# A change to a kernel

A Trainium2 kernel in raw Bass. Each change is traced through the code before it is run; then its result is given, and at the end why.

## The inputs

From the reference program:

~~~python
D_MODEL = 1024
BATCH = 1
SEQ = 256
DEPTH = 2
N_MEM = 256
HEAD_DIM = 64
ROT_DIM = HEAD_DIM // 4
ROPE_THETA = 500000.0
MEM_HEADS = 4
MEM_WIDTH = MEM_HEADS * HEAD_DIM
MIX_WIDTH = D_MODEL
PRIMARY_WIDTH = MIX_WIDTH - MEM_WIDTH
NSA_HEADS = PRIMARY_WIDTH // HEAD_DIM
NSA_KV_GROUPS = 3
NSA_GROUP_SIZE = NSA_HEADS // NSA_KV_GROUPS
NSA_KV_WIDTH = NSA_KV_GROUPS * HEAD_DIM
CMP_BLOCK = 32
CMP_STRIDE = 16
CMP_HIDDEN = 256
SEL_BLOCK = 64
SEL_TOPK = 16
WINDOW = 512
Q_BLOCK = 64
NSA_IN = PRIMARY_WIDTH + 6 * NSA_KV_WIDTH + 3 * NSA_HEADS + MEM_WIDTH
RWKV_HEADS = PRIMARY_WIDTH // HEAD_DIM
DECAY_LORA = 64
AAA_LORA = 64
GATE_LORA = 128
RWKV_SHIFT_W = 3 * PRIMARY_WIDTH + DECAY_LORA + AAA_LORA + GATE_LORA
RWKV_IN = RWKV_SHIFT_W + MEM_WIDTH
RWKV_GN_EPS = HEAD_DIM * 1e-5
FFN_HIDDEN = ((8 * D_MODEL + 3 * 256 - 1) // (3 * 256)) * 256
NORM_EPS = 1e-6
NEG = -1e30
FORCE = 1e6
kernel_name = 'hybrid_nsa_rwkv7_memory_trunk'
~~~

The reference program's inputs, by name, type and shape:

~~~text
x: float32 [1, 256, 1024]
mem: float32 [1, 256, 1024]
positions: int32 [1, 256]
mem_norm_g: float32 [1024]
w_mem_kv: float32 [1024, 512]
pre_mix_g: float32 [2, 1024]
post_mix_g: float32 [2, 1024]
pre_ffn_g: float32 [2, 1024]
post_ffn_g: float32 [2, 1024]
w_out: float32 [2, 1024, 1024]
w_ffn_in: float32 [2, 1024, 5632]
w_ffn_out: float32 [2, 2816, 1024]
nsa_w_in: float32 [1, 1024, 2212]
nsa_gate_b: float32 [1, 36]
nsa_cmp_pos_k: float32 [1, 32, 64]
nsa_cmp_pos_v: float32 [1, 32, 64]
nsa_cmp_k_w1: float32 [1, 2048, 256]
nsa_cmp_k_w2: float32 [1, 256, 64]
nsa_cmp_v_w1: float32 [1, 2048, 256]
nsa_cmp_v_w2: float32 [1, 256, 64]
rwkv_w_in: float32 [1, 1024, 2816]
rwkv_mu: float32 [1, 2560]
rwkv_w0: float32 [1, 768]
rwkv_w2: float32 [1, 64, 768]
rwkv_a0: float32 [1, 768]
rwkv_a2: float32 [1, 64, 768]
rwkv_g2: float32 [1, 128, 768]
rwkv_k_k: float32 [1, 768]
rwkv_k_a: float32 [1, 768]
rwkv_r_k: float32 [1, 12, 64]
rwkv_ln_g: float32 [1, 768]
rwkv_ln_b: float32 [1, 768]
~~~

## The kernel

This version passes the check below. Parts that the changes do not touch are left out, as marked.

~~~python
from contextlib import ExitStack
import numpy as np
import concourse.bass as bass
from concourse import mybir
ALU = mybir.AluOpType
ACT = mybir.ActivationFunctionType
AX = mybir.AxisListType
F32 = mybir.dt.float32
F32R = mybir.dt.float32r
I32 = mybir.dt.int32
P = 128
D = 1024
SEQ = 256
TT = SEQ // P
KD = D // P
HD = 64
MEM_HEADS = 4
MEM_W = MEM_HEADS * HD
PRIM = D - MEM_W
HEADS = PRIM // HD
GROUPS = 3
KVW = GROUPS * HD
ROT = HD // 4
HALF = ROT // 2
ROPE_THETA = 500000.0
CMP_BLOCK = 32
CMP_STRIDE = 16
CMP_HIDDEN = 256
NCMP = (SEQ - CMP_BLOCK) // CMP_STRIDE + 1
CJ = CMP_BLOCK * HD // P
GATES = 3 * HEADS
LORA = 64
GLORA = 128
SHIFT_W = 3 * PRIM + 2 * LORA + GLORA
NSA_IN = PRIM + 6 * KVW + GATES + MEM_W
RWKV_IN = SHIFT_W + MEM_W
FFN = ((8 * D + 3 * 256 - 1) // (3 * 256)) * 256
FC = 256
NFC = FFN // FC
KF = FFN // P
FT = PRIM // P
EPS = 1e-6
GN_EPS = HD * 1e-5
NEG = -1e30
SCALE = float(HD) ** -0.5
KAPPA = float(np.exp(-0.5))
BLK = 16
O_KC, O_VC, O_KS, O_VS, O_KW, O_VW, O_G, O_MQ = (
    PRIM, PRIM + KVW, PRIM + 2 * KVW, PRIM + 3 * KVW, PRIM + 4 * KVW, PRIM + 5 * KVW,
    PRIM + 6 * KVW, PRIM + 6 * KVW + GATES)
A_MEMG, A_PREMIX, A_PREFFN, A_POSK, A_POSV = 0, 8, 24, 40, 56
NA = 72
B_MU, B_W0, B_A0, B_KK, B_KA, B_RK, B_LNG, B_LNB = 0, 20, 26, 32, 38, 44, 50, 56
NB = 62
MAGIC = 12582912.0
TURN = [6.28125, 2029.0 / 2**20, 2 * np.pi - 6.28125 - 2029.0 / 2**20]
RAW, SPL = 5, 3
SLOTS = 3
PIECE = 2048
def weight_pieces(w_mem_kv, nsa_w_in, w1k, w1v, w_out, w_ffn_in, w_ffn_out, rwkv_w_in):
    out, start = [], {}
    def kt_view(w):
        return w.rearrange("(k p) n -> p k n", p=P)
# ... lines 64 to 74 left out
    for layer in range(2):
# ... lines 76 to 90 left out
RWKV_ORDER = [9, 3, 4, 5, 0, 1, 2, 6, 7, 8, 10]
def trunk(nc, x, mem, positions, mem_norm_g, w_mem_kv, pre_mix_g, post_mix_g, pre_ffn_g, post_ffn_g,
# ... lines 93 to 95 left out
    pieces, first = weight_pieces(w_mem_kv, nsa_w_in[0], nsa_cmp_k_w1[0], nsa_cmp_v_w1[0], w_out,
                                  w_ffn_in, w_ffn_out, rwkv_w_in[0])
    NPIECES = len(pieces)
    with ExitStack() as ctx:
        ARENA = (nc.sbuf_base + 127) // 128 * 128
        ROOM = nc.sbuf_usable_end - ARENA
        base = [0]
        def at(offset, name, shape, dt=F32):
            n = 4 * int(np.prod(shape[1:]))
            assert offset + n <= ROOM, (name, offset, n)
            return nc.alloc_sbuf_tensor_at(name, shape, dt, offset=ARENA + offset)
        def put(name, shape, dt=F32):
            n = 4 * int(np.prod(shape[1:]))
            t = at(base[0], name, shape, dt)
            base[0] += (n + 31) // 32 * 32
            return t
        raw = put("w_raw", [P, RAW, PIECE])
        w_hi = put("w_hi", [P, SPL, PIECE], F32R)
        w_lo = put("w_lo", [P, SPL, PIECE], F32R)
        h = put("h", [P, TT, D])
        o_xh = base[0]
        xh = put("x_hi", [P, KD, SEQ], F32R)
        o_xl = base[0]
        xl = put("x_lo", [P, KD, SEQ], F32R)
        o_hn = base[0]
        hn = put("hn", [P, TT, D])
        gain = put("post_gain", [P, D])
        mkv = put("mem_kv", [P, TT, 2 * MEM_W])
        mkT = put("mem_kT", [P, 2, SEQ])
        mqT = put("mem_qT", [P, 2, SEQ])
# ... lines 126 to 142 left out
        PH = base[0]
# ... lines 144 to 155 left out
        KC = at(o, "cmp_inT", [P, 2 * GROUPS, SEQ])
        sc = at(o, "block_scores", [P, TT, HEADS, NCMP])
        o += 6144
        KB = CJ * GROUPS * NCMP
# ... lines 160 to 188 left out
        rtq = at(PH + 4 * TT * NSA_IN + 12288, "rope_tmp_q", [P, 4, TT, HEADS, HALF])
        hh = at(PH, "hidden_hi", [P, KF, SEQ], F32R)
        hl = at(PH + 4 * KF * SEQ, "hidden_lo", [P, KF, SEQ], F32R)
        o = PH + 8 * KF * SEQ
        sg = at(o, "silu", [P, 2, SEQ])
        hid = at(o + 2048, "hidden", [P, 2, SEQ])
        A6 = 4 * FT * SEQ
        C6 = 4 * FT * TT * (P + 1) + 16
        rT, k_T, aT, kkT, gT = (at(PH + A6 * i, n, [P, FT, SEQ]) for i, n in enumerate(
            ("rT", "kT_rwkv", "aT", "kkT", "out_gateT")))
        y_tok = at(PH + 3 * A6, "y_tok", [P, TT, PRIM])
        o = PH + 5 * A6
        o_v = o
# ... lines 202 to 220 left out
        lora = at(o_hn, "lora_w2_a2", [P, PRIM])
        wg = at(o_hn + 6144, "lora_in", [P, 2, SEQ])
        g2 = at(o_hn + 3072, "gate_w2", [P, PRIM])
        gsq = at(o_hn + 4096, "gn_squares", [P, PRIM])
        def pair_buffers(s):
            if s == 0:
                spots = [o_xh, o_xh + 2048, o_xh + 4096, o_xl, o_xl + 2048, o_xl + 4096, o_hn]
            else:
                spots = [o_v + 2048 * i for i in range(6)] + [o_hn + 2048]
            n = f"_{'ab'[s]}"
            half = spots[6]
            return dict(
                DA=at(spots[0], "D_Arb" + n, [P, 2, 2, P]), KR=at(spots[1], "Aak_Ark" + n, [P, 2, 2, P]),
                T=at(spots[2], "Dt_Et" + n, [P, 2, 2, P]), S2=at(spots[3], "pow2" + n, [P, 2, 2, P]),
                S4=at(spots[4], "pow4" + n, [P, 2, 2, P]),
                R=at(spots[5], "R" + n, [P, 2, P]), S8=at(half, "pow8" + n, [P, 2, P]),
                U=[at(half + 1024 + 512 * i, f"U{i}" + n, [P, 2, HD]) for i in range(2)])
        PB = [pair_buffers(s) for s in range(2)]
        sm1 = at(o_hn, "scores_1", [P, SLOTS, 2, SEQ])
        pT1 = at(o_xl, "probsT_1", [P, SLOTS, 4, P])
        SM, PT = [sm, sm1], [pT, pT1]
        psum = ctx.enter_context(nc.psum_tensor("ps", [P, 8, 512], F32))
        def sem(name):
            return ctx.enter_context(nc.semaphore(name))
        landed = [sem(f"w_landed{i}") for i in range(RAW)]
        hi_done = sem("w_hi_done")
        lo_done = sem("w_lo_done")
        used = sem("w_used")
# ... lines 249 to 270 left out
            sem("b_sc"), sem("b_sub"), sem("b_exp"), sem("b_p"), sem("b_tp"), sem("b_pt"))
        a_sc, a_max, a_exp, a_coef, a_p, a_tp, a_ptA, a_ptD, a_pv, a_hi, a_lo = (
            sem("a_sc"), sem("a_max"), sem("a_exp"), sem("a_coef"), sem("a_p"), sem("a_tp"), sem("a_ptA"),
            sem("a_ptD"), sem("a_pv"), sem("a_hi"), sem("a_lo"))
        p_acc, p_sq, p_tmp, p_rms, p_h = (
            sem("p_acc"), sem("p_sq"), sem("p_tmp"), sem("p_rms"), sem("p_h"))
        up_silu, up_mul, up_hi, up_lo = (
            sem("up_silu"), sem("up_mul"), sem("up_hi"), sem("up_lo"))
        in_lora, fm_out, shifted, shb_zero = sem("in_lora"), sem("fm_out"), sem("shifted"), sem("shift_zero")
        l_act, z_mm, a_mm, z_ev, a_ev = sem("lora_act"), sem("z_mm"), sem("a_mm"), sem("z_ev"), sem("a_ev")
        g_mm, g_ev, cs_ok, ex_ok = sem("g_mm"), sem("g_ev"), sem("sums_ok"), sem("exps_ok")
        kk_ok, sq_ok, ss_mm, ss_ev, ss_rt, kn_ok = (
            sem("kk_ok"), sem("sq_ok"), sem("ss_mm"), sem("ss_ev"), sem("ss_rt"), sem("kn_ok"))
        r_ok, rk_ok, bo_mm, bo_ev, bk_ok, ar_ok, tk_mm, tk_ev = (
# ... lines 285 to 294 left out
        def raw_view(i):
            src = pieces[i]
            return raw[:, i % RAW, 0:src.shape[1] * src.shape[2]].rearrange("p (k n) -> p k n", k=src.shape[1])
        def size(i):
            src = pieces[i]
            return src.shape[1] * src.shape[2]
        def kt_of(buf, i, k):
            src = pieces[i]
            n = src.shape[2]
            return buf[:, i % SPL, k * n:(k + 1) * n]
        land_value, count = [], [0] * RAW
        for i in range(NPIECES):
            count[i % RAW] += 16
            land_value.append(count[i % RAW])
        GEMM_ACC = [2, 3, 6, 7]
        NORM_COL = [A_MEMG, A_PREMIX, A_PREFFN, A_PREMIX + 8, A_PREFFN + 8]
        def rows(queue, dst, r, src):
            n = int(np.prod(src.shape)) // P
            v = src if len(src.shape) == 1 else src.rearrange("a b -> (a b)")
            queue.dma_start(dst[r:r + n, :], v.rearrange("(r p) -> r p", p=P)).then_inc(in_vec, 16)
        LOADS_A = [(rowsA, A_MEMG, mem_norm_g), (rowsA, A_PREMIX, pre_mix_g), (rowsA, A_PREFFN, pre_ffn_g),
                   (rowsA, A_POSK, nsa_cmp_pos_k[0]), (rowsA, A_POSV, nsa_cmp_pos_v[0])]
        LOADS_B = [(rowsB, B_MU, rwkv_mu[0]), (rowsB, B_W0, rwkv_w0[0]), (rowsB, B_A0, rwkv_a0[0]),
                   (rowsB, B_KK, rwkv_k_k[0]), (rowsB, B_KA, rwkv_k_a[0]), (rowsB, B_RK, rwkv_r_k[0]),
                   (rowsB, B_LNG, rwkv_ln_g[0]), (rowsB, B_LNB, rwkv_ln_b[0])]
        N_VEC = len(LOADS_A) + len(LOADS_B)
        @block.sync
        def _(sp):
            def load_piece(i):
                if i >= RAW:
                    sp.wait_ge(lo_done, i - RAW + 1)
                sp.dma_start(raw_view(i), pieces[i]).then_inc(landed[i % RAW], 16)
            sp.dma_start(hn[:], mem[0].rearrange("(t p) d -> p t d", p=P)).then_inc(in_mem, 16)
            for item in LOADS_B:
                rows(sp, *item)
# ... lines 330 to 338 left out
        def rows_of(head):
            return slice(HD * (head % 2), HD * (head % 2) + HD)
        nsa_units = [(f, e, t, "nsa") for f in range(FT) for e in range(2) for t in range(TT)]
        mem_units = [(f, e, t, "mem") for f in range(FT, KD) for e in range(2) for t in range(TT)]
        UNITS = [nsa_units + mem_units, mem_units]
        UBASE = [0, len(nsa_units + mem_units)]
        FBASE = [0, KD - FT]
        SC_BANK, PT_BANK = (0, 1, 4), (2, 3, 5)
        LAG_T, LAG_V = 3, 5
        def branches(unit):
            return (2, unit[2] + 1) if unit[3] == "nsa" else (1, TT)
        TURNS = ([("dup", j) for j in range(6)] + [("q", f) for f in range(FT)]
                 + [("dup", j) for j in range(6, 12)] + [("mq", 0), ("mq", 1), ("mk", 0), ("mk", 1)])
        NTURN = len(TURNS) // 2
        PE_STEPS = ["gram", "sq2", "r2", "sq4", "r3", "sq8", "j", "f", "z", "f2", "uj", "f4", "uf", "uf2", "uf4", "y", "s"]
        DVE_STEPS = ["Dt", "D", "Et", "K", "R2", "R3", "J", "Z", "U1", "U2", "U3", "U"]
        ACT_STEPS = ["S2", "S4", "S8", "F", "F2", "F4", "Y", "S"]
        NPAIR = FT // 2
        Y_BANK = (0, 1, 4)
        ROUNDS = TT * NPAIR
        DVE_AFTER = dict(zip(DVE_STEPS, ["gram"] * 4 + ["r2", "r3", "j", "z", "uj", "uf", "uf2", "uf4"]))
        ACT_AFTER = dict(zip(ACT_STEPS, ["sq2", "sq4", "sq8", "f", "f2", "f4", "y", "s"]))
        PE_AFTER = dict(zip(PE_STEPS, PE_STEPS))
        STAGGER = 0
        def in_turn(after):
            todo = [(len(PE_STEPS) * d + PE_STEPS.index(pe_step) + STAGGER * s, s, i, d, name)
                    for d in range(ROUNDS) for s in range(2) for i, (name, pe_step) in enumerate(after.items())
                    if d < NPAIR or pe_step != "s"]
            return [(d, s, name) for _, s, _, d, name in sorted(todo)]
        def normed_heads(d):
            t, c, k = d // NPAIR, 2 * P * (d % NPAIR), 4 * (d % NPAIR)
            return (y_tok[:, t, c:c + 2 * P].rearrange("p (h n) -> p h n", n=HD),
                    gsq[:, c:c + 2 * P].rearrange("p (h n) -> p h n", n=HD), [g[:, k:k + 4] for g in gst])
        def step(steps, d, name):
            last = 1 if steps[-1] in ("s", "S") else 0
            return len(steps) * d - last * max(0, d - NPAIR) + steps.index(name) + 1
        @block.gpsimd
        def _(pool):
            chain = [0]
            def link(ins):
                chain[0] += 1
                ins.then_inc(s_pool, 1)
                pool.wait_ge(s_pool, chain[0])
# ... lines 382 to 403 left out
            pool.affine_select(bc, bc, [[P, TT], [-CMP_STRIDE, NCMP]], ALU.is_ge, NEG,
                               base=1 - CMP_BLOCK, channel_multiplier=1).then_inc(consts, 1)
            link(pool.memset(rowok[:], 1.0))
            pool.affine_select(rowok[:], rowok[:], [[P, TT]], ALU.is_ge, 0.0, base=1 - CMP_BLOCK,
                               channel_multiplier=1).then_inc(consts, 1)
            def load_gain(m):
                if m:
                    pool.wait_ge(p_tmp, TT * m)
                g = (post_mix_g, post_ffn_g)[m % 2]
                pool.dma_start(gain[:], g[m // 2:m // 2 + 1, :].to_broadcast([P, D])).then_inc(in_gain, 16)
# ... lines 414 to 431 left out
            def scale_probs(layer):
                for i, unit in enumerate(UNITS[layer]):
                    u = UBASE[layer] + i
                    nbr, nk = branches(unit)
                    pool.wait_ge(a_coef, u + 1)
                    for b in range(nbr):
                        v = SM[layer][:, u % SLOTS, b, 0:nk * P]
                        ins = pool.tensor_scalar(v, v, coef[:, u % SLOTS, b:b + 1], None, ALU.mult)
                    ins.then_inc(a_p, 1)
# ... lines 441 to 470 left out
            def gn_square(d):
                pool.wait_ge(gn_sub, d + 1)
                y3, q3, _ = normed_heads(d)
                pool.tensor_tensor(q3, y3, y3, ALU.mult).then_inc(gn_sq, 1)
# ... lines 475 to 488 left out
        def _(pe):
            def three(dst, ah, al, bh, bl, start, stop):
                pe.matmul(dst, ah, bh, start=start, stop=False)
                pe.matmul(dst, ah, bl, start=False, stop=False)
                return pe.matmul(dst, al, bh, start=False, stop=stop)
            def norm(n):
                for t in range(TT):
                    pe.wait_ge((n_scA, n_scD)[t], n + 1)
                    for b in range(KD // 2):
                        for j in range(2):
                            k = 2 * b + j
                            ins = pe.transpose(psum[:, b, j * SEQ + t * P:j * SEQ + (t + 1) * P],
                                               hn[:, t, k * P:(k + 1) * P], ident[:])
                        if t:
                            ins.then_inc(n_tp, 1)
            def normed(n, kk):
                if kk % 2 == 0:
                    pe.wait_ge(n_lo, 4 * n + kk // 2 + 1)
            def token_gemm(g, ah, al):
                i0 = first["mem"] if g == 0 else first["nsa"] + 2 * (g - 1)
                n = pieces[i0].shape[2]
                for hf in range(2):
                    pe.wait_ge(lo_done, i0 + hf + 1)
                    for t in range(TT):
# ... lines 513 to 521 left out
                        if hf == 1 and t == 0:
                            ins.then_inc(tok_mm, 1)
                            if g == 0:
                                norm(1)
                    ins.then_inc(used, 1)
            def turn(k):
                if k >= 4:
                    pe.wait_ge((tp0A, tp0D)[k % 2], (k - 4) // 2 + 1)
                for j in range(2):
                    kind, n = TURNS[2 * k + j]
                    for t in range(TT):
                        src = {"dup": lambda: dup[:, t, n, :], "q": lambda: pr[:, t, n * P:(n + 1) * P],
                               "mq": lambda: pr[:, t, O_MQ + n * P:O_MQ + (n + 1) * P],
                               "mk": lambda: mkv[:, t, n * P:(n + 1) * P]}[kind]()
                        ins = pe.transpose(psum[:, k % 4, j * SEQ + t * P:j * SEQ + (t + 1) * P], src, ident[:])
                ins.then_inc(tp0, 1)
            def cmp_gemm():
                for kv in range(2):
                    pe.wait_ge(kp_hi, kv + 1)
                    pe.wait_ge(kp_lo, kv + 1)
                    for hf in range(2):
                        i = first["cmp"] + 2 * kv + hf
                        pe.wait_ge(lo_done, i + 1)
                        for j in range(CJ // 2):
                            jj = CJ // 2 * hf + j
                            ins = three(psum[0:GROUPS * NCMP, 4 + kv, 0:CMP_HIDDEN], kph[kv][:, jj, :], kpl[kv][:, jj, :],
                                        kt_of(w_hi, i, j), kt_of(w_lo, i, j), start=jj == 0, stop=jj == CJ - 1)
                        ins.then_inc(used, 1)
            def scores(layer, i):
                unit = UNITS[layer][i]
# ... lines 552 to 564 left out
            def probs_turn(layer, i):
                unit = UNITS[layer][i]
                u = UBASE[layer] + i
                nbr, nk = branches(unit)
                pe.wait_ge(a_p, u + 1)
                if u >= SLOTS:
                    pe.wait_ge((a_ptA, a_ptD)[(u - SLOTS) % 2], (u - SLOTS) // 2 + 1)
                for b in range(nbr):
                    for k in range(nk):
                        ins = pe.transpose(psum[:, PT_BANK[u % SLOTS], (b * nk + k) * P:(b * nk + k + 1) * P],
                                           SM[layer][:, u % SLOTS, b, k * P:(k + 1) * P], ident[:])
                ins.then_inc(a_tp, 1)
            def values(layer, i):
                unit = UNITS[layer][i]
                u = UBASE[layer] + i
                f, e, t, kind = unit
                nbr, nk = branches(unit)
                head = 2 * f + e
                pe.wait_ge((a_ptA, a_ptD)[u % 2], u // 2 + 1)
                fi = f + FBASE[layer]
                if e == 0 and t == 0 and (f >= 2 or layer):
                    pe.wait_ge(a_lo, fi - 1)
                dst = psum[rows_of(e), 6 + f % 2, t * P:(t + 1) * P]
                todo = []
                for b in range(nbr):
                    for k in range(nk):
                        if kind == "nsa":
                            c = (O_VS, O_VW)[b] + HD * (f // 2)
                            lhs = pr[:, k, c:c + HD]
                        else:
                            c = MEM_W + HD * (head - HEADS)
                            lhs = mkv[:, k, c:c + HD]
                        todo.append((lhs, PT[layer][:, u % SLOTS, b * nk + k, :]))
                if kind == "nsa":
                    todo.append((vcs[:, f // 2, :], pcT[:, t, head, :]))
                for n, (lhs, rhs) in enumerate(todo):
                    ins = pe.matmul(dst, lhs, rhs, start=n == 0, stop=n == len(todo) - 1)
                ins.then_inc(a_pv, 1)
            def attention(layer):
                n = len(UNITS[layer])
                for s in range(n + LAG_V):
                    if s < n:
                        scores(layer, s)
                    if 0 <= s - LAG_T < n:
                        probs_turn(layer, s - LAG_T)
                    if 0 <= s - LAG_V < n:
                        values(layer, s - LAG_V)
            def full_gemm(i0, kt_n, ah, al, ready=None, base=0, n_ready=0):
                for j in range(kt_n // 2):
                    pe.wait_ge(lo_done, i0 + j + 1)
                    if j < n_ready:
                        pe.wait_ge(ready, base + j + 1)
                    for t in range(TT):
                        for nh in range(2):
                            for k in range(2):
                                kk = 2 * j + k
                                c = slice(512 * nh, 512 * nh + 512)
                                ins = three(psum[:, GEMM_ACC[2 * t + nh], :], ah[:, kk, t * P:(t + 1) * P],
                                            al[:, kk, t * P:(t + 1) * P], kt_of(w_hi, i0 + j, k)[:, c],
                                            kt_of(w_lo, i0 + j, k)[:, c], start=kk == 0, stop=kk == kt_n - 1)
                        if t == 0 and j == kt_n // 2 - 1:
                            ins.then_inc(p_acc, 1)
                    ins.then_inc(used, 1)
            def feature_strip(i, bank, norm_step=None):
                pe.wait_ge(lo_done, i + 1)
                for j in range(2):
                    c = slice(P * j, P * j + P)
                    for k in range(KD):
                        if norm_step is not None and j == 0:
                            normed(norm_step, k)
                        ins = three(psum[:, bank, j * SEQ:(j + 1) * SEQ], kt_of(w_hi, i, k)[:, c],
                                    kt_of(w_lo, i, k)[:, c], xh[:, k, :], xl[:, k, :], start=k == 0, stop=k == KD - 1)
                ins.then_inc(used, 1)
            def ffn(layer):
                for c in range(NFC):
                    if c >= 2:
                        pe.wait_ge(up_mul, NFC * layer + c - 1)
                    for part in range(2):
                        feature_strip(first["up", layer] + 2 * c + part, 2 * (c % 2) + part,
                                      2 + 2 * layer if c == 0 and part == 0 else None)
                pe.wait_ge(up_mul, NFC * layer + NFC - 1)
                full_gemm(first["down", layer], KF, hh, hl, up_lo, NFC * layer, NFC)
            pe.wait_ge(consts, 1)
            pe.wait_ge(in_vec, 16 * N_VEC)
            pe.transpose(psum[:, 7, 0:NA], rowsA[:], ident[0:NA, 0:NA])
            pe.transpose(psum[:, 7, P:P + NB], rowsB[:], ident[0:NB, 0:NB]).then_inc(vec_tp, 1)
            norm(0)
            token_gemm(0, mh, ml)
# ... lines 653 to 705 left out
            attention(0)
            pe.wait_ge(a_lo, KD)
            full_gemm(first["out", 0], KD, xh, xl)
            norm(2)
            ffn(0)
            norm(3)
            def strip(q):
                if q >= 2:
                    pe.wait_ge(fm_out, q - 1)
                feature_strip(first["rwkv"] + q, 4 + q % 2, 3 if q == 0 else None)
# ... lines 716 to 719 left out
            pe.wait_ge(shifted, 1)
            pe.wait_ge(a_lo, KD)
            for j in range(FT // 2):
                if j:
# ... lines 724 to 772 left out
            def gemm2(s, bank, pairs):
                for kind, (lhs, rhs) in enumerate(pairs):
                    for e in range(2):
                        ins = pe.matmul(psum[:, bank, (2 * kind + e) * P:(2 * kind + e + 1) * P], lhs(e), rhs(e), start=True, stop=True)
                ins.then_inc(pm[s], 1)
            def applied(s, bank, lhs, rhs):
                for e in range(2):
                    ins = pe.matmul(psum[:, bank, e * HD:(e + 1) * HD], lhs(e), rhs(e), start=True, stop=True)
                ins.then_inc(pm[s], 1)
# ... lines 782 to 785 left out
                def V(s, n, d=d):
                    pe.wait_ge(pv[s], step(DVE_STEPS, d, n))
                def A(s, n, d=d):
                    pe.wait_ge(pa[s], step(ACT_STEPS, d, n))
# ... lines 790 to 892 left out
        def _(act):
            split = [0]
            def split_to(n):
                for i in range(split[0], min(n, NPIECES)):
                    act.wait_ge(landed[i % RAW], land_value[i])
                    if i >= SPL:
                        act.wait_ge(used, i - SPL + 1)
                    act.activation(w_hi[:, i % SPL, 0:size(i)], raw[:, i % RAW, 0:size(i)], ACT.Copy).then_inc(hi_done, 1)
                split[0] = max(split[0], min(n, NPIECES))
            def norm(n):
# ... lines 903 to 916 left out
                for t in range(TT):
                    act.wait_ge((n_sqA, n_sqD)[t], n + 1)
                    act.activation(rms[:, t:t + 1], ssq[:, t:t + 1], ACT.Sqrt, bias=cst[:, 0:1], scale=1.0 / D).then_inc(n_rms, 1)
                    if t == 0:
                        act.wait_ge(n_inv, TT * n + 1)
                        act.activation(hn[:, 0, :], src[:, 0, :], ACT.Copy, scale=rin[:, 0:1]).then_inc(n_scA, 1)
                if n == 0:
                    split_to(1)
# ... lines 925 to 934 left out
            def token_out(g):
                act.wait_ge(tok_mm, g + 1)
                dst = mkv[:, 0, :] if g == 0 else pr[:, 0, 512 * (g - 1):min(512 * g, NSA_IN)]
                act.activation(dst, psum[:, 4 + 2 * (g % 2), 0:dst.shape[1]], ACT.Copy).then_inc(tok_evA, 1)
            def turn_out(k):
                act.wait_ge(tp0, k + 1)
                src = psum[:, k % 4, :].rearrange("p (j n) -> p j n", j=2)
                kind, n = TURNS[2 * k]
                if k < 3:
                    act.activation(KC[0:HD, n:n + 2, :], src[0:HD], ACT.Copy)
                    act.activation(KC[HD:P, n:n + 2, 0:SEQ - 1], src[HD:P, :, 1:SEQ], ACT.Copy).then_inc(tp0A, 1)
                else:
                    dst = {"dup": kT, "q": qT, "mq": mqT, "mk": mkT}[kind]
                    n = n - 6 if kind == "dup" else n
                    act.activation(dst[:, n:n + 2, :], src, ACT.Copy).then_inc(tp0A, 1)
            def attention(layer):
                n = len(UNITS[layer])
                for s in range(n + LAG_V + 1):
# ... lines 953 to 962 left out
                    if 0 <= i < n and (UBASE[layer] + i) % 2 == 0:
# ... lines 964 to 968 left out
                        act.activation(PT[layer][:, u % SLOTS, 0:nbr * nk, :],
                                       psum[:, PT_BANK[u % SLOTS], 0:nbr * nk * P].rearrange("p (k n) -> p k n", n=P),
                                       ACT.Copy).then_inc(a_ptA, 1)
                    i = s - LAG_V
                    if 0 <= i < n and i % 4 == 3:
                        f = UNITS[layer][i][0]
                        act.wait_ge(a_pv, UBASE[layer] + i + 1)
                        act.activation(xh[:, f, :], psum[:, 6 + f % 2, 0:SEQ], ACT.Copy).then_inc(a_hi, 1)
            def post(m, last_piece):
                for t in range(TT):
                    if t == 0:
                        act.wait_ge(p_acc, m + 1)
                    else:
                        act.wait_ge(used, last_piece)
                    act.activation(psum[:, 4 * t:4 * t + 2, :], psum[:, 4 * t + 2:4 * t + 4, :], ACT.Square,
                                   accum_out=ssq[:, 2 + t:3 + t]).then_inc(p_sq, 1)
                    act.wait_ge(p_sq, TT * m + t + 1)
                    act.activation(post_rms[:, t:t + 1], ssq[:, 2 + t:3 + t], ACT.Sqrt, bias=cst[:, 0:1],
                                   scale=1.0 / D).then_inc(p_rms, 1)
            def ffn(layer):
                u0 = NFC * layer
                def hidden_hi(c):
                    act.wait_ge(up_mul, u0 + c + 1)
                    act.activation(hh[:, 2 * c:2 * c + 2, :], hid[:], ACT.Copy).then_inc(up_hi, 1)
                for c in range(NFC):
                    i = first["up", layer] + 2 * c
                    split_to(i + 3)
                    act.wait_ge(used, i + 1)
                    if c:
                        act.wait_ge(up_mul, u0 + c)
                    act.activation(sg[:], psum[:, 2 * (c % 2), :].rearrange("p (j n) -> p j n", j=2), ACT.Silu).then_inc(up_silu, 1)
                    if c:
                        hidden_hi(c - 1)
                    split_to(i + 4)
                hidden_hi(NFC - 1)
                i0 = first["down", layer]
                for j in range(KF // 2):
                    split_to(i0 + j + 3)
            for item in LOADS_A:
                rows(act, *item)
# ... lines 1009 to 1016 left out
            for g in range(1, 6):
# ... lines 1018 to 1021 left out
                if g == 4:
# ... lines 1023 to 1025 left out
                    act.wait_ge(kp_f, 1)
                    act.activation(kph[0][:], kpf[:], ACT.Copy).then_inc(kp_hi, 1)
                    act.wait_ge(kp_f, 2)
                    act.activation(kph[1][:], kpf[:], ACT.Copy).then_inc(kp_hi, 1)
            i = first["cmp"]
            split_to(i + 3)
# ... lines 1032 to 1034 left out
            for kv in range(2):
                act.wait_ge(used, i + 2 * kv + 2)
                if kv == 0:
                    act.wait_ge(kp_lo, 2)
                act.activation(hc[:, kv, :], psum[0:GROUPS * NCMP, 4 + kv, 0:CMP_HIDDEN], ACT.Gelu_apprx_tanh).then_inc(c_gelu, 1)
            turn_out(4)
            act.wait_ge(c_tp, 1)
            act.activation(hcT[:], psum[:, 6, 0:4 * GROUPS * NCMP].rearrange("p (k n) -> p k n", k=4), ACT.Copy).then_inc(c_ht, 1)
            for k in range(6, NTURN, 2):
                turn_out(k)
            act.wait_ge(c_kt, 1)
            act.activation(kcT[:], psum[:, 7, 256:256 + GROUPS * NCMP], ACT.Copy).then_inc(c_ktv, 1)
            split_to(i + 7)
            for t in range(TT):
# ... lines 1049 to 1051 left out
            for t in range(TT):
                for q in range(3):
                    act.wait_ge(b_tp, 3 * t + q + 1)
                    act.activation(pcT[:, t, 4 * q:4 * q + 4, :],
                                   psum[0:NCMP, 3 * t + q, :].rearrange("p (h n) -> p h n", h=4), ACT.Copy).then_inc(b_pt, 1)
            attention(0)
            i = first["out", 0]
# ... lines 1059 to 1065 left out
            def strip_out(q):
                act.wait_ge(used, first["rwkv"] + q + 1)
                src = psum[:, 4 + q % 2, :].rearrange("p (j n) -> p j n", j=2)
                if q == 10:
                    act.activation(mqT[:], src, ACT.Copy).then_inc(fm_out, 1)
                    return
                if q == 0:
                    act.wait_ge(shb_zero, 3)
                if q >= 2:
                    act.wait_ge(shifted, q - 1)
                act.activation(shb[q % 2][:, :, 1:SEQ + 1], src, ACT.Copy).then_inc(fm_out, 1)
            def col(base, f):
                return colB[:, base + f:base + f + 1]
            for q in range(11):
# ... lines 1080 to 1097 left out
                if q == 2:
                    for j in range(FT // 2):
                        act.wait_ge(g_mm, j + 1)
                        act.activation(gT[:, 2 * j:2 * j + 2, :], psum[:, j, :].rearrange("p (j n) -> p j n", j=2), ACT.Copy).then_inc(g_ev, 1)
                if q == 3:
                    act.wait_ge(cs_ok, 1)
# ... lines 1104 to 1120 left out
            COPIES = {"S2": (2, "S2"), "S4": (0, "S4"), "S8": (2, "S8"), "F": (0, "S2"), "F2": (1, "S4"), "F4": (2, "S8")}
            def gn_root(d):
                act.wait_ge(gn_var, d + 1)
                var = normed_heads(d)[2][1]
                act.activation(var, var, ACT.Sqrt, bias=cst[:, 1:2], scale=1.0 / HD).then_inc(gn_rt, 1)
# ... lines 1126 to 1163 left out
        def _(dve):
            chain = [0]
            def link(ins):
                chain[0] += 1
                ins.then_inc(s_dve, 1)
                dve.wait_ge(s_dve, chain[0])
            split = [0]
            def split_to(n):
                for i in range(split[0], min(n, NPIECES)):
                    dve.wait_ge(hi_done, i + 1)
                    dve.tensor_tensor(w_lo[:, i % SPL, 0:size(i)], raw[:, i % RAW, 0:size(i)], w_hi[:, i % SPL, 0:size(i)],
                                      ALU.subtract).then_inc(lo_done, 1)
                split[0] = max(split[0], min(n, NPIECES))
# ... lines 1177 to 1190 left out
            def norm(n):
                src = hn if n == 0 else h
                if n < 2:
                    norm_start(n)
                for t in range(TT):
                    dve.wait_ge(n_rms, TT * n + t + 1)
                    dve.reciprocal(rin[:, t:t + 1], rms[:, t:t + 1]).then_inc(n_inv, 1)
                    if t == 0 and n >= 2:
                        norm_start(n)
                dve.wait_ge(n_inv, TT * (n + 1))
                dve.tensor_scalar(hn[:, 1, :], src[:, 1, :], rin[:, 1:2], None, ALU.mult).then_inc(n_scD, 1)
            def norm_lo(n):
                dl, dh = (ml, mh) if n == 0 else (xl, xh)
                for b in range(KD // 2):
                    dve.wait_ge(n_hi, 4 * n + b + 1)
                    for j in range(2):
                        k = 2 * b + j
                        c = NORM_COL[n] + k
                        ins = dve.scalar_tensor_tensor(dl[:, k, :], psum[:, b, j * SEQ:(j + 1) * SEQ], colA[:, c:c + 1],
                                                       dh[:, k, :], ALU.mult, ALU.subtract)
                    ins.then_inc(n_lo, 1)
            def token_out(g):
                i0 = first["mem"] if g == 0 else first["nsa"] + 2 * (g - 1)
                dve.wait_ge(used, i0 + 2)
                dst = mkv[:, 1, :] if g == 0 else pr[:, 1, 512 * (g - 1):min(512 * g, NSA_IN)]
                dve.tensor_copy(dst, psum[:, 5 + 2 * (g % 2), 0:dst.shape[1]]).then_inc(tok_evD, 1)
            def turn_out(k):
                dve.wait_ge(tp0, k + 1)
                src = psum[:, k % 4, :].rearrange("p (j n) -> p j n", j=2)
                kind, n = TURNS[2 * k]
                if k < 3:
                    dve.tensor_copy(KC[0:HD, n:n + 2, :], src[0:HD])
                    dve.tensor_copy(KC[HD:P, n:n + 2, 0:SEQ - 1], src[HD:P, :, 1:SEQ]).then_inc(tp0D, 1)
                else:
                    dst = {"dup": kT, "q": qT, "mq": mqT, "mk": mkT}[kind]
                    n = n - 6 if kind == "dup" else n
                    dve.tensor_copy(dst[:, n:n + 2, :], src).then_inc(tp0D, 1)
            def rope(a, b, cos, sin, tmp, done=None):
                dve.tensor_tensor(tmp[0], a, cos, ALU.mult)
                dve.tensor_tensor(tmp[1], b, sin, ALU.mult)
                dve.tensor_tensor(tmp[2], a, sin, ALU.mult)
                link(dve.tensor_tensor(tmp[3], b, cos, ALU.mult))
                dve.tensor_tensor(a, tmp[0], tmp[1], ALU.subtract)
                ins = dve.tensor_tensor(b, tmp[2], tmp[3], ALU.add)
                if done is None:
                    link(ins)
                else:
                    ins.then_inc(done, 1)
            def rope_heads(col, heads, tmp, done):
                v = pr[:, :, col:col + heads * HD].rearrange("p t (h d) -> p t h d", d=HD)
                tr = trig[:, 0:TT]
                cos, sin = (tr[:, :, i, :].unsqueeze(2).to_broadcast([P, TT, heads, HALF]) for i in (1, 0))
                rope(v[:, :, :, 0:HALF], v[:, :, :, HALF:ROT], cos, sin, tmp, done)
            def attention(layer):
                n = len(UNITS[layer])
                for s in range(n + LAG_V + 1):
                    if s < n:
# ... lines 1248 to 1260 left out
                        link(ins)
                        dve.tensor_scalar(nbias[:, u % SLOTS, 0:nbr], mx[:, u % SLOTS, 0:nbr], -SCALE, None, ALU.mult).then_inc(a_max, 1)
                    i = s - 1
                    if 0 <= i < n:
# ... lines 1265 to 1284 left out
                    if 0 <= i < n and i % 4 == 3:
                        f = UNITS[layer][i][0]
                        dve.wait_ge(a_hi, f + FBASE[layer] + 1)
                        dve.tensor_tensor(xl[:, f, :], psum[:, 6 + f % 2, 0:SEQ], xh[:, f, :], ALU.subtract).then_inc(a_lo, 1)
            def post(m):
                dve.wait_ge(in_gain, 16 * (m + 1))
                for t in range(TT):
                    dve.wait_ge(p_sq, TT * m + t + 1)
                    dve.tensor_tensor(hn[:, t, :].rearrange("p (b n) -> p b n", b=2), psum[:, 4 * t + 2:4 * t + 4, :],
                                      gain[:].rearrange("p (b n) -> p b n", b=2), ALU.mult).then_inc(p_tmp, 1)
                    dve.wait_ge(p_rms, TT * m + t + 1)
                    dve.wait_ge(p_tmp, TT * m + t + 1)
                    link(dve.reciprocal(post_rin[:, t:t + 1], post_rms[:, t:t + 1]))
                    dve.scalar_tensor_tensor(h[:, t, :], hn[:, t, :], post_rin[:, t:t + 1], h[:, t, :],
                                             ALU.mult, ALU.add).then_inc(p_h, 1)
            def ffn(layer):
                u0 = NFC * layer
                def hidden_lo(c):
                    dve.wait_ge(up_hi, u0 + c + 1)
                    dve.tensor_tensor(hl[:, 2 * c:2 * c + 2, :], hid[:], hh[:, 2 * c:2 * c + 2, :],
                                      ALU.subtract).then_inc(up_lo, 1)
                for c in range(NFC):
                    i = first["up", layer] + 2 * c
                    split_to(i + 3)
                    if c:
                        hidden_lo(c - 1)
                        dve.wait_ge(up_lo, u0 + c)
                    split_to(i + 4)
                    dve.wait_ge(up_silu, u0 + c + 1)
                    dve.wait_ge(used, i + 2)
                    dve.tensor_tensor(hid[:], sg[:], psum[:, 2 * (c % 2) + 1, :].rearrange("p (j n) -> p j n", j=2),
                                      ALU.mult).then_inc(up_mul, 1)
                hidden_lo(NFC - 1)
                i0 = first["down", layer]
                for j in range(KF // 2):
                    split_to(i0 + j + 3)
            norm(0)
            dve.wait_ge(vec_tp, 1)
# ... lines 1323 to 1347 left out
            PI = float(np.nextafter(np.float32(np.pi), np.float32(0)))
# ... lines 1349 to 1379 left out
            dve.tensor_tensor(gates[:], pr[:, :, O_G:O_G + GATES], gateb[:].unsqueeze(1).to_broadcast([P, TT, GATES]),
                              ALU.add).then_inc(gl_s, 1)
            dve.wait_ge(trig_s, 1)
            small = [rt[:, 48 * k:48 * k + 48].rearrange("p (t h d) -> p t h d", t=TT, d=HALF) for k in range(4)]
# ... lines 1384 to 1433 left out
            def col(base, f):
                return colB[:, base + f:base + f + 1]
            def shift(q):
                dve.wait_ge(fm_out, q + 1)
                f0 = 2 * RWKV_ORDER[q]
                dst = wg if q == 0 else (rT, k_T, vT)[f0 // FT]
                j0 = 0 if q == 0 else f0 % FT
                link(dve.tensor_tensor(dst[:, j0:j0 + 2, :], shb[q % 2][:, :, 0:SEQ], shb[q % 2][:, :, 1:SEQ + 1], ALU.subtract))
                for i in range(2):
                    ins = dve.scalar_tensor_tensor(dst[:, j0 + i, :], dst[:, j0 + i, :], col(B_MU, f0 + i),
                                                   shb[q % 2][:, i, 1:SEQ + 1], ALU.mult, ALU.add)
                ins.then_inc(shifted, 1)
# ... lines 1446 to 1510 left out
            def mask(i, n=1):
                return dmask[:, i:i + n, :].rearrange("p k n -> p (k n)").unsqueeze(1).to_broadcast([P, 2, n * P])
            def gn_mean(d):
                for s in range(2):
                    dve.wait_ge(pa[s], step(ACT_STEPS, d, "Y"))
                y3, _, st3 = normed_heads(d)
                if d >= NPAIR:
                    dve.wait_ge(gn_ok, d - NPAIR + 1)
                link(dve.tensor_reduce(st3[0], y3, AX.X, ALU.add))
                link(dve.tensor_scalar(st3[0], st3[0], 1.0 / HD, None, ALU.mult))
                dve.tensor_tensor(y3, y3, st3[0].unsqueeze(2).to_broadcast([P, 4, HD]), ALU.subtract).then_inc(gn_sub, 1)
            def gn_variance(d):
                dve.wait_ge(gn_sq, d + 1)
                _, q3, st3 = normed_heads(d)
                dve.tensor_reduce(st3[1], q3, AX.X, ALU.add).then_inc(gn_var, 1)
            def gn_scale(d):
                y3, _, st3 = normed_heads(d)
                dve.wait_ge(gn_rt, d + 1)
                link(dve.reciprocal(st3[2], st3[1]))
                dve.tensor_tensor(y3, y3, st3[2].unsqueeze(2).to_broadcast([P, 4, HD]), ALU.mult).then_inc(gn_ok, 1)
            for d, s, name in in_turn(DVE_AFTER):
                t = d // NPAIR
                b, B0 = PB[s], 4 * s
                def M(n):
                    dve.wait_ge(pm[s], step(PE_STEPS, d, n))
                def own(n):
                    dve.wait_ge(pv[s], step(DVE_STEPS, d, n))
                def uu(bank):
                    return psum[:, B0 + bank, 0:2 * HD].rearrange("p (e n) -> p e n", e=2)
                R = b["R"][:].rearrange("p e n -> p (e n)")
# ... lines 1541 to 1595 left out
_NAMES = ["x", "mem", "positions", "mem_norm_g", "w_mem_kv", "pre_mix_g", "post_mix_g", "pre_ffn_g", "post_ffn_g",
# ... lines 1597 to 1599 left out
def kernel(**inputs):
# ... lines 1601 to 1604 left out
    for name in _NAMES:
        a = np.ascontiguousarray(inputs[name])
        arrays[name] = a
        args.append(nc.dram_tensor(name, a.shape, mybir.dt.from_np(a.dtype), kind="ExternalInput").ap())
    out = nc.dram_tensor("out", (1, SEQ, D), F32, kind="ExternalOutput").ap()
# ... lines 1610 to 1613 left out
~~~

## The check

Each version is built for the chip and then run in the instruction-level simulator with its race detector on. The run must end, and the outputs must be finite and agree with the reference within bounds. A version can fail by a data race, a semaphore race, a deadlock, NaN or inf, wrong values, a read of memory that it has not written, or a refusal by the build. The simulator fills memory that was never written with NaN and refuses most reads of bytes that still belong to an earlier tile. The race detector takes semaphore waits and drains, with what follows from them, as order. Queue order serves between TensorE's matmuls and transposes, except in the row-tile case below; on another engine it does not order a compute instruction's write after an earlier compute instruction's read, whatever the distance. It also counts as data races, when nothing orders them, two engines on one PSUM bank and 32-partition quadrant, reads included; two matmuls from different row tiles of one tiling mode into one bank and quadrant; and two Pool instructions in which different Q7 cores both read or both write the same 16 partitions, the cores being counted from each operand's start partition. A wait on an engine's compute instruction covers its earlier compute instructions. Most reads of SBUF or PSUM bytes last written under another tensor's name are refused, padding included.

## Change 1, to the kernel above

~~~diff
--- before.py
+++ after.py
@@ -113,10 +113,9 @@
         w_hi = put("w_hi", [P, SPL, PIECE], F32R)
         w_lo = put("w_lo", [P, SPL, PIECE], F32R)
         h = put("h", [P, TT, D])
-        o_xh = base[0]
-        xh = put("x_hi", [P, KD, SEQ], F32R)
-        o_xl = base[0]
-        xl = put("x_lo", [P, KD, SEQ], F32R)
+        o_x = base[0]
+        xx = put("x_hi_lo", [P, KD, 2, SEQ], F32R)
+        xh, xl = xx[:, :, 0, :], xx[:, :, 1, :]
         o_hn = base[0]
         hn = put("hn", [P, TT, D])
         gain = put("post_gain", [P, D])
@@ -192,6 +191,7 @@
         o = PH + 8 * KF * SEQ
         sg = at(o, "silu", [P, 2, SEQ])
         hid = at(o + 2048, "hidden", [P, 2, SEQ])
+        side = at(o + 4096, "lo_products", [P, 2, 2, SEQ])
         A6 = 4 * FT * SEQ
         C6 = 4 * FT * TT * (P + 1) + 16
         rT, k_T, aT, kkT, gT = (at(PH + A6 * i, n, [P, FT, SEQ]) for i, n in enumerate(
@@ -224,7 +224,7 @@
         gsq = at(o_hn + 4096, "gn_squares", [P, PRIM])
         def pair_buffers(s):
             if s == 0:
-                spots = [o_xh, o_xh + 2048, o_xh + 4096, o_xl, o_xl + 2048, o_xl + 4096, o_hn]
+                spots = [o_x + 2048 * i for i in range(6)] + [o_hn]
             else:
                 spots = [o_v + 2048 * i for i in range(6)] + [o_hn + 2048]
             n = f"_{'ab'[s]}"
@@ -237,7 +237,7 @@
                 U=[at(half + 1024 + 512 * i, f"U{i}" + n, [P, 2, HD]) for i in range(2)])
         PB = [pair_buffers(s) for s in range(2)]
         sm1 = at(o_hn, "scores_1", [P, SLOTS, 2, SEQ])
-        pT1 = at(o_xl, "probsT_1", [P, SLOTS, 4, P])
+        pT1 = at(o_x, "probsT_1", [P, SLOTS, 4, P])
         SM, PT = [sm, sm1], [pT, pT1]
         psum = ctx.enter_context(nc.psum_tensor("ps", [P, 8, 512], F32))
         def sem(name):
@@ -274,8 +274,8 @@
             sem("a_ptD"), sem("a_pv"), sem("a_hi"), sem("a_lo"))
         p_acc, p_sq, p_tmp, p_rms, p_h = (
             sem("p_acc"), sem("p_sq"), sem("p_tmp"), sem("p_rms"), sem("p_h"))
-        up_silu, up_mul, up_hi, up_lo = (
-            sem("up_silu"), sem("up_mul"), sem("up_hi"), sem("up_lo"))
+        up_silu, up_mul, up_hi, up_lo, up_side, up_gate = (
+            sem("up_silu"), sem("up_mul"), sem("up_hi"), sem("up_lo"), sem("up_side"), sem("up_gate"))
         in_lora, fm_out, shifted, shb_zero = sem("in_lora"), sem("fm_out"), sem("shifted"), sem("shift_zero")
         l_act, z_mm, a_mm, z_ev, a_ev = sem("lora_act"), sem("z_mm"), sem("a_mm"), sem("z_ev"), sem("a_ev")
         g_mm, g_ev, cs_ok, ex_ok = sem("g_mm"), sem("g_ev"), sem("sums_ok"), sem("exps_ok")
@@ -635,13 +635,25 @@
                         ins = three(psum[:, bank, j * SEQ:(j + 1) * SEQ], kt_of(w_hi, i, k)[:, c],
                                     kt_of(w_lo, i, k)[:, c], xh[:, k, :], xl[:, k, :], start=k == 0, stop=k == KD - 1)
                 ins.then_inc(used, 1)
+            def wide_strip(i, bank, norm_step=None):
+                pe.wait_ge(lo_done, i + 1)
+                for j in range(2):
+                    c = slice(P * j, P * j + P)
+                    for k in range(KD):
+                        if norm_step is not None and j == 0:
+                            normed(norm_step, k)
+                        pe.matmul(psum[:, bank + j, :], kt_of(w_hi, i, k)[:, c], xx[:, k, :, :].rearrange("p c n -> p (c n)"),
+                                  start=k == 0, stop=False)
+                        ins = pe.matmul(psum[:, bank + j, 0:SEQ], kt_of(w_lo, i, k)[:, c], xh[:, k, :],
+                                        start=False, stop=k == KD - 1)
+                ins.then_inc(used, 1)
             def ffn(layer):
                 for c in range(NFC):
                     if c >= 2:
                         pe.wait_ge(up_mul, NFC * layer + c - 1)
                     for part in range(2):
-                        feature_strip(first["up", layer] + 2 * c + part, 2 * (c % 2) + part,
-                                      2 + 2 * layer if c == 0 and part == 0 else None)
+                        wide_strip(first["up", layer] + 2 * c + part, 4 * (c % 2) + 2 * part,
+                                   2 + 2 * layer if c == 0 and part == 0 else None)
                 pe.wait_ge(up_mul, NFC * layer + NFC - 1)
                 full_gemm(first["down", layer], KF, hh, hl, up_lo, NFC * layer, NFC)
             pe.wait_ge(consts, 1)
@@ -993,13 +1005,18 @@
                 for c in range(NFC):
                     i = first["up", layer] + 2 * c
                     split_to(i + 3)
-                    act.wait_ge(used, i + 1)
                     if c:
                         act.wait_ge(up_mul, u0 + c)
-                    act.activation(sg[:], psum[:, 2 * (c % 2), :].rearrange("p (j n) -> p j n", j=2), ACT.Silu).then_inc(up_silu, 1)
-                    if c:
-                        hidden_hi(c - 1)
-                    split_to(i + 4)
+                    for part in range(2):
+                        act.wait_ge(used, i + 1 + part)
+                        bank = 4 * (c % 2) + 2 * part
+                        act.activation(side[:, part], psum[:, bank:bank + 2, SEQ:2 * SEQ], ACT.Copy).then_inc(up_side, 1)
+                        if part == 0:
+                            act.wait_ge(up_gate, u0 + c + 1)
+                            act.activation(sg[:], sg[:], ACT.Silu).then_inc(up_silu, 1)
+                            if c:
+                                hidden_hi(c - 1)
+                            split_to(i + 4)
                 hidden_hi(NFC - 1)
                 i0 = first["down", layer]
                 for j in range(KF // 2):
@@ -1306,14 +1323,17 @@
                 for c in range(NFC):
                     i = first["up", layer] + 2 * c
                     split_to(i + 3)
+                    bank = 4 * (c % 2)
+                    dve.wait_ge(up_side, 2 * (u0 + c) + 1)
+                    dve.tensor_tensor(sg[:], psum[:, bank:bank + 2, 0:SEQ], side[:, 0], ALU.add).then_inc(up_gate, 1)
                     if c:
                         hidden_lo(c - 1)
                         dve.wait_ge(up_lo, u0 + c)
                     split_to(i + 4)
+                    dve.wait_ge(up_side, 2 * (u0 + c) + 2)
+                    link(dve.tensor_tensor(hid[:], psum[:, bank + 2:bank + 4, 0:SEQ], side[:, 1], ALU.add))
                     dve.wait_ge(up_silu, u0 + c + 1)
-                    dve.wait_ge(used, i + 2)
-                    dve.tensor_tensor(hid[:], sg[:], psum[:, 2 * (c % 2) + 1, :].rearrange("p (j n) -> p j n", j=2),
-                                      ALU.mult).then_inc(up_mul, 1)
+                    dve.tensor_tensor(hid[:], sg[:], hid[:], ALU.mult).then_inc(up_mul, 1)
                 hidden_lo(NFC - 1)
                 i0 = first["down", layer]
                 for j in range(KF // 2):
~~~

### Trace

1. Hunks in order.
   - `xh`/`xl` become views of one tensor `x_hi_lo` [P, 8, 2, 256]; base `o_x`, 16384 bytes as before.
   - `side` [P,2,2,256] (4096 bytes) at `o + 4096`, behind `hid`.
   - `pair_buffers(0)` spots move to `o_x + 2048*i`; `pT1` moves to `o_x`.
   - New semaphores `up_side`, `up_gate`.
   - PE: `wide_strip`, banks `4*(c%2) + 2*part + j`.
   - ACT: two side copies, in-place Silu on `sg`, reordered waits.
   - DVE: two PSUM+`side` adds, in-place product in `hid`; its `used` wait goes.

2. Layout of `xx`. Each k takes 2048 bytes: hi in the first 1024, lo in the second. `xh[:, k, :]` is a unit-step row of 256, and `xx[:, k, :, :].rearrange("p c n -> p (c n)")` is 512 contiguous float32r elements, within the 512 moving limit. Printed uses of `xh` and `xl` index a middle k and slice the last dim, which fits a view. Uses in left-out lines, and any leftover `o_xh`, cannot be judged.

3. Do the relocated aliases overwrite live data? Spots cover `o_x`..`o_x+12287`, which is k 0..5 hi and lo. Layer 1 memory attention writes f = 6, 7 at byte 12288 upward, untouched. Formerly the spots also covered k 0..5 of both tensors. `pT1` is 3·4·128·4 = 6144 bytes, k 0..2, also clear of f = 6, 7.

4. `pT1` formerly shared bytes with S2, S4 and R; now it shares with DA, KR and T. Could DVE fill DA while PE still reads `pT1`? `DVE_AFTER` ties Dt, D, Et and K to "gram", and `M(n)` waits on `pm[s]`. With `attention(1)` ahead of the rounds on PE, that wait covers the earlier value matmuls. The exact place of `attention(1)` is left out. The strips' reads of `xh` precede the `pT1` writes through `a_tp` if strip 10 precedes attention, which the old overlay on `xl` 0..5 required as well.

5. Space for `side`. KF = 22, so `o` = PH + 45056 and `side` ends at PH + 53248, against PH + 49152 before. PH's full value is left out, so the total cannot be formed; growth is 4 KiB in the FFN overlay only. RWKV's five feature tensors alone take 30720, with `v`, the C6-sized buffers and more above them.
   Does any early writer of the layer 1 phase use those 4096 bytes before the layer 0 FFN ends? The `shb_zero` memsets and buffers in left-out lines could; nothing printed places one there. This stays open.

6. Matmul groups, c = 0 part 0: banks 0 (j=0) and 1 (j=1). k=0 wide matmul, `start=True`, overwrites all 512 columns and sets their bits; then `w_lo·xh` adds into 0:256. Through k=7, columns 0:256 hold wh·xh + wl·xh and 256:512 hold wh·xl. Their sum is exactly the former three products. No matmul that writes the upper half has `stop=True`; the PSUM page of the Trainium skill says that `last_mm` has no effect on hardware and that hardware allows a synchronised read inside a group, so no value changes on the chip.

7. Norm overlap at c = 0. norm(2) transposes sit in banks 0..3. `normed(2, 0)` waits `n_lo` ≥ 9, so bank 0's readers are done before the first write. j=0 steps through k=6's wait, `n_lo` ≥ 12, so banks 1..3 are drained before j=1 and part 1. The wide operand's lo half at k is written by `norm_lo` under that same wait, both k's of the pair.

8. Banks 4..7 at c = 1 have no `up_mul` wait. Among their last users are the out GEMM and `post`: Square writes 4,5 and DVE reads 6,7. DVE waits `p_sq` in `post`, and `norm_lo(2)` follows it on DVE, so PE's `n_lo` waits cover both engines. At c = 2, `up_mul` ≥ 1 covers DVE's reads of banks 0..3, and through its `up_side` waits ACT's. Last, c = 10 uses banks 0..3 and c = 9 uses 4..7; `full_gemm` into 2,3,6,7 comes after `up_mul` ≥ 11.

9. Bank sharing inside one c. ACT copies banks 0,1 after `used` ≥ i+1 while PE fills 2,3. DVE reads 0,1 only after `up_side` ≥ 2c+1. ACT then waits `up_gate`, and copies 2,3 after `used` ≥ i+2; DVE reads 2,3 after `up_side` ≥ 2c+2. The removed DVE wait `used` ≥ i+2 now follows through ACT.

10. SBUF reuse at c = 1, layer 0. ACT waits `up_mul` ≥ 1 before rewriting `side[:,0]`, so the c = 0 adds and product are done. DVE's new write of `sg` comes after `up_side` ≥ 3, incremented after that `up_mul` wait, so its own earlier read of `sg` is ordered by a semaphore, not queue order. `hid` is overwritten after `hidden_lo(0)` waited `up_hi` ≥ 1 and `up_lo` ≥ 1: both readers are done.

11. Product: `hid` add is wrapped in `link`, `sg` comes through `up_silu` ≥ c+1, and output and second input are the same access pattern. `hid` is incomplete between add and product; can `hidden_hi` see the sum? It waits `up_mul` u0+c+1, raised only by the product. Closed.

12. Layer 1 counts: u0 = 11, so c = 0 waits `up_side` 23 and 24, `up_gate` 12, `up_silu` 12. Layer 0 leaves 22, 11, 11. They match; each semaphore has one incrementing engine.

13. Deadlock, middle c. ACT: `split_to(i+3)` (piece i+2 needs `used` ≥ i, already awaited), `up_mul`, `used` i+1, copy, `up_gate`. DVE: its split, `up_side`, `up_gate`, then `hidden_lo(c-1)` waits `up_hi`. ACT: Silu, `hidden_hi(c-1)`, `split_to(i+4)` (needs `used` i+1), then `used` i+2. PE's strip i+1 needs `lo_done` i+2, done in DVE's second split of the trip before. DVE's `split_to(i+4)` follows ACT's. Loads wait on `lo_done` five pieces back. No cycle. At c = 10 the extra piece is the second down piece, under the same conditions.

14. Operands: each DVE add has one PSUM and one SBUF input, both [P,2,256]; two-bank reads already occur in `post`. Start partition 0 throughout.

15. The riskiest printed access is DVE's rewrite of `sg` at each c, closed by `dve.wait_ge(up_side, 2 * (u0 + c) + 1)` behind ACT's `up_mul` wait. What remains open is unseen users of the new `side` bytes or old `xh`/`xl` handles. No printed line leads to a fault, so the forecast is a pass.

Verdict before the run: it passes the check (chance of passing: 80 in 100).

### Result

The version failed with a data race.

~~~text
PsumBankConflict: PSUM bank conflict (core 0): Activation READ(ps) and the earlier PE WRITE(ps) both use PSUM bank 2, partitions 0-31, and nothing orders them: the earlier instruction is PE instruction #1597 and engine Activation is only synchronized with PE instructions through #1595.
Prior Instruction I-2460 :  PE Matmult out=[dt.float32@ps_set+1024:[[4096, 128], [1, 512]]] in=[dt.float32r@w_lo_51_set:[[6144, 128], [1, 512]], dt.float32r@hidden_hi_115_set:[[5632, 128], [1, 128]]] start_tensor_calc=False stop_tensor_calc=False tile_size=(128, 128) tile_position=(0, 0) 
Current Instruction I-5964 : ACT Activation wait:S[w_used]>=42 out=[dt.float32@lo_products_119_set+512:[[1024, 128], [1, 512]]] in=[dt.float32@ps_set+1280:[[4096, 128], [512, 2], [1, 256]], 0, 1, 0] func=ActivationFunctionType.Copy  update:S[up_side]++1
~~~

## Trying a fix

ACT, after `w_used` >= 42, copies columns 256:512 of banks 2 and 3 into part 1 of `side`. With `first["up", 0]` = 20 this is c = 10, i = 40. PE's #1597 writes bank 2 from `hidden_hi` and `w_lo`: the second matmul of `three` in the down `full_gemm`. ACT is ordered only through #1595. The guard before that GEMM waits `NFC * layer + NFC - 1`, 10 in layer 0, which proves only c = 9 consumed. Formerly c = 10 used banks 0 and 1, so that count sufficed; `wide_strip` gives it banks 0 to 3. Step 8 misread the count as 11. The GEMM must wait for product 11, which follows both ACT's copies and DVE's adds. The same line serves layer 1, with 22 instead of 21.

~~~diff
--- before.py
+++ after.py
@@ -655,5 +655,5 @@
                         wide_strip(first["up", layer] + 2 * c + part, 4 * (c % 2) + 2 * part,
                                    2 + 2 * layer if c == 0 and part == 0 else None)
-                pe.wait_ge(up_mul, NFC * layer + NFC - 1)
+                pe.wait_ge(up_mul, NFC * layer + NFC)
                 full_gemm(first["down", layer], KF, hh, hl, up_lo, NFC * layer, NFC)
             pe.wait_ge(consts, 1)
~~~

The last product follows `up_side` and thus ACT's copies, and DVE's own adds through `link`, so banks 2 and 3 are free. No cycle arises: that product needs strips 40 and 41, already issued, and splits of pieces 42 and 43, whose slots are freed by `used` up to 41. No space changes. The remaining risk is a hidden fault later, in left-out RWKV users of the `side` bytes or the relocated overlays. Chance of passing: 85 in 100.

The patched version passed the check.

The pass bears out the cause and the new count in both layers; the patched version was not run on a chip. The patch cures the fault. "The GEMM must wait for product 11" is stricter than the rule: bank 2 and bank 3 need only the end of their reads at c = 10, by ACT's copy and DVE's add, and product 11 comes after both. Given up is the down GEMM's overlap with the end of c = 10: banks 6 and 7 needed no wait for c = 10, and the product itself needed none. The forecast's remaining risk was a guess at left-out lines.

## Why change 1 failed

The check's rule decides: two engines on one PSUM bank and quadrant need an order, reads included. Before the change, c = 10 lay outside the accumulators' banks, so ten products were enough.

A chip can be harmed too: where the two accesses overlap in time, the Trainium skill's PSUM page gives `PSUM_COLLISION` and wrong reads. A `start=True` matmul that comes before the reads overwrites c = 10's sums (not run).

The trace in hindsight. Step 8 went wrong: "`full_gemm` into 2,3,6,7 comes after `up_mul` ≥ 11". Substituting NFC = 11 in the printed wait, 0 + 11 − 1, would have shown the fault before the run. The same step had already put c = 10 in banks 0..3, so banks 2 and 3 stood in both lists. The later guard, `up_lo` 11, comes only at j = 10, long after `start=True` at kk = 0.

Step 9 checks bank sharing only inside one c, and step 13 only looks for a cycle, so neither caught the hand-over from the last strip to the down GEMM. Step 15 therefore named the wrong riskiest access: the rewrite of `sg` is ordered, while the reads of banks 2 and 3 at c = 10 were not. Its "No printed line leads to a fault" is false for the same reason, since the deciding lines are all printed.

To carry over. When a change widens the PSUM banks that a double-buffered loop uses, evaluate numerically the wait before the next consumer of those banks, and check whether it covers the last trip or only the one before.
